# A change to a kernel

A Trainium2 kernel in Tile. Each change is traced through the code before it is run; then its result is given, and at the end why.

## The inputs

From the reference program:

~~~python
D_MODEL = 1024
BATCH = 1
SEQ = 2048
DEPTH = 1
GLA_HEADS = 4
GLA_DK = 64
GLA_DV = 128
GLA_GATE_RANK = 16
GLA_GATE_TAU = 16.0
GLA_CHUNK = 64
GLA_QK = GLA_HEADS * GLA_DK
GLA_V = GLA_HEADS * GLA_DV
ATTN_HEADS = 8
ATTN_HEAD_DIM = 64
ATTN_DIM = ATTN_HEADS * ATTN_HEAD_DIM
DILATED_PAIRS = ((128, 1), (512, 4), (2048, 16))
ATTN_BLOCK = 128
MIX_WIDTH = GLA_V + ATTN_DIM
IN_SPLITS = (GLA_QK, GLA_QK, GLA_V, GLA_V, GLA_GATE_RANK, ATTN_DIM, ATTN_DIM, ATTN_DIM)
IN_WIDTH = sum(IN_SPLITS)
D_FF = 2816
CONV_WIDTH = 3
N_MOD = 6
EPS = 1e-6
kernel_name = "hybrid_gla_dilated_attn_convffn_block"
_drawn_inputs = setup_inputs
def setup_inputs(seed: int = 0) -> dict:
    key = jax.random.key(seed)
    ks = jax.random.split(key, 17)
    f32 = jnp.float32
    L = DEPTH
    def nrm(k, shape, scale):
        return jax.random.normal(k, shape, f32) * scale
    return {
        "x": nrm(ks[0], (BATCH, SEQ, D_MODEL), 1.0),
        "c": nrm(ks[1], (BATCH, D_MODEL), 1.0),
        "w_ada": nrm(ks[2], (L, D_MODEL, N_MOD * D_MODEL), 0.5 * D_MODEL ** -0.5),
        "b_ada": nrm(ks[3], (L, N_MOD * D_MODEL), 0.02),
        "norm1_g": 1.0 + nrm(ks[4], (L, D_MODEL), 0.02),
        "w_in": nrm(ks[5], (L, D_MODEL, IN_WIDTH), D_MODEL ** -0.5),
        "gla_w_gate": nrm(ks[6], (L, GLA_GATE_RANK, GLA_QK), GLA_GATE_RANK ** -0.5),
        "gla_b_gate": nrm(ks[7], (L, GLA_QK), 0.02),
        "gla_norm_g": 1.0 + nrm(ks[8], (L, GLA_DV), 0.02),
        "q_norm_g": 1.0 + nrm(ks[9], (L, ATTN_HEAD_DIM), 0.02),
        "k_norm_g": 1.0 + nrm(ks[10], (L, ATTN_HEAD_DIM), 0.02),
        "w_out": nrm(ks[11], (L, MIX_WIDTH, D_MODEL), MIX_WIDTH ** -0.5),
        "norm2_g": 1.0 + nrm(ks[12], (L, D_MODEL), 0.02),
        "w_up": nrm(ks[13], (L, D_MODEL, 2 * D_FF), D_MODEL ** -0.5),
        "conv_w": nrm(ks[14], (L, CONV_WIDTH, 2 * D_FF), CONV_WIDTH ** -0.5),
        "conv_b": nrm(ks[15], (L, 2 * D_FF), 0.02),
        "w_down": nrm(ks[16], (L, D_FF, D_MODEL), D_FF ** -0.5),
    }
def setup_inputs(seed=0):
    import zlib
    import numpy as np
    out = dict(_drawn_inputs(seed))
    spreads = {}
    factors = {'norm1_g': 8.0,
     'gla_b_gate': 8.0,
     'gla_norm_g': 8.0,
     'q_norm_g': 8.0,
     'k_norm_g': 8.0,
     'norm2_g': 8.0,
     'conv_b': 8.0}
    for name, (base, spread) in spreads.items():
        noise = np.random.default_rng([zlib.crc32(name.encode()), seed]).standard_normal(out[name].shape)
        drawn = base * np.exp(spread * noise) if base else spread * noise
        out[name] = __import__('jax').numpy.asarray(drawn.astype(out[name].dtype))
    for name, factor in factors.items():
        out[name] = (out[name] * factor).astype(out[name].dtype)
    return out
~~~

## The kernel

This version passes the check below. Parts that the changes do not touch are left out, as marked.

~~~python
import math
from contextlib import ExitStack
import numpy as np
import concourse.bass as bass
import concourse.tile as tile
from concourse import mybir
from concourse.masks import make_identity
F32 = mybir.dt.float32
F32R = mybir.dt.float32r
U32 = mybir.dt.uint32
AF = mybir.ActivationFunctionType
ALU = mybir.AluOpType
# ... lines 13 to 15 left out
P = 128
T = 512
NCH = 4
KD = 8
NF = 22
EPS = 1e-6
BIG = 1e30
# ... lines 23 to 26 left out
ORDER = "W0 V0 q0 q1 q2 g0 q3 V1 q4 g1 q5 q6 g2 q7 g3 W1".split()
CONST_COLS = {}
TC = dict(schedule_with_timeline_sim=True)
# ... lines 30 to 43 stand in the diff
    j1, q1 = r1 // 4, r1 % 4
    j4, b4, l4 = p // 32, (p % 32) // 8, p % 8
    m = ((j1[:, None] == j4[None, :]) & (l1[:, None] == l4[None, :])).astype(np.float64)
    cols["x1"] = m
    cols["x4"] = m.T
# ... lines 49 to 56 stand in the diff
    off = 0
    arrs = []
    for n, a in cols.items():
        CONST_COLS[n] = (off, a.shape[1])
        off += a.shape[1]
        arrs.append(np.asarray(a, np.float32))
    return np.ascontiguousarray(np.concatenate(arrs, 1))
def mask_table():
    p = np.arange(P) % 32
    q = np.arange(32)
    ms = []
    for s in (16, 8, 4, 2, 1):
        same = p[:, None] // (2 * s) == q[None, :] // (2 * s)
        ms.append(same & (p[:, None] % (2 * s) < s) & (q[None, :] % (2 * s) >= s))
    return np.ascontiguousarray(np.concatenate(ms, 1).astype(np.uint32))
# ... lines 72 to 78 stand in the diff
    acc = 0.0
    done = object()
    for _ in b:
# ... lines 82 to 86 left out
    for _ in a:
# ... lines 88 to 91 left out
    for _ in b:
# ... lines 93 to 98 left out
    for _ in a:
# ... lines 100 to 103 left out
class K:
    def __init__(self, tc, A, ctx):
        self.tc, self.nc, self.A, self.ctx = tc, tc.nc, A, ctx
# ... lines 107 to 110 left out
        self.wlo = pool("wlo", 4)
        self.hp = pool("hp", 10)
# ... lines 113 to 116 left out
        self.at = pool("at", 1)
# ... lines 118 to 127 left out
    def C(self, name):
        o, n = CONST_COLS[name]
        return self.ct[:, o:o + n]
    def pa(self, name="psa"):
        return self.psa.tile([P, T], F32, name="psa")
# ... lines 133 to 137 left out
    def copy(self, out, in_):
        self.evac += 1
        if self.evac % 2:
            self.nc.scalar.copy(out, in_)
        else:
            self.nc.vector.tensor_copy(out, in_)
    def consts(self):
        nc, A = self.nc, self.A
# ... lines 146 to 148 left out
        self.mk = self.cload("masks", MASKS.shape, U32)
        self.halo = self.const.tile([P, 44, 2], F32, name="halo")
        raw = self.at.tile([P, T], F32, name="graw", tag="pt", bufs=5)
        self.gw = self.const.tile([96, 256], F32R, name="gw")
        self.tie(nc.vector.memset(raw[0:96, 0:256], 0.0), self.lastmm)
        for r in (0, 32, 64):
            self.loads.append(nc.sync.dma_start(raw[r:r + 16, 0:256], A["gla_w_gate"]))
            if r < 64:
                self.loads.append(nc.sync.dma_start(raw[r + 16:r + 17, 0:256], A["gla_b_gate"]))
        nc.vector.tensor_copy(self.gw, raw[0:96, 0:256])
        nc.vector.tensor_tensor(self.gw[32:64], raw[32:64, 0:256], self.gw[32:64].bitcast(F32), op=ALU.subtract)
        self.gB = self.cload("gla_norm_g", (P, P))
# ... lines 161 to 169 stand in the diff
        for i in range(2):
            t = self.const.tile([P, 4, P], F32, name=f"sbd{i}")
            nc.vector.memset(t, 0.0)
            self.sb.append(t)
    def scratch(self):
        d = lambda n, s: self.dr.tile(list(s), F32, name=n)
        self.D = []
        for c in range(NCH):
            self.D.append(dict(
                gq=d(f"gq{c}", [2, P, T]), gk=d(f"gk{c}", [2, P, T]), gv=d(f"gv{c}", [T, T]), rg=d(f"rg{c}", [T, T]),
                la=d(f"la{c}", [T, 256]),
                q=d(f"q{c}", [4, P, T]), qn=d(f"qn{c}", [4, P, T]), k=d(f"k{c}", [4, P, T]), kn=d(f"kn{c}", [4, P, T]), k4=d(f"k4{c}", [4, P, T]), v=d(f"v{c}", [4, T, P]),
                y=d(f"y{c}", [8, P, T]), x1=d(f"x1{c}", [8, P, T])))
    def wslot(self, src, n=1024):
        nc = self.nc
        raw = self.wraw.tile([P, 1088], F32, name="wraw")
# ... lines 186 to 188 left out
        hi = self.whi.tile([P, 1088], F32R, name="whi")
        lo = self.wlo.tile([P, 1088], F32R, name="wlo")
# ... lines 191 to 193 left out
    def wblock(self, src, k, m):
        hi, lo = self.wslot(src, k * m)
# ... lines 196 to 232 left out
    def weights(self, name, *idx, ahead=3):
# ... lines 234 to 236 left out
        key, w = self.wready[self.wpos]
# ... lines 238 to 241 left out
    def mm3(self, ps, ws, hs, first=True, shared=False):
# ... lines 243 to 249 left out
        self.hist.append((n, self.lastmm))
    def ada_setup(self):
        nc, c = self.nc, self.A["c"]
        self.cond = self.const.tile([P, 1024], F32, name="cond")
        nc.sync.dma_start(self.cond, bass.AP(tensor=c.tensor, offset=c.offset, ap=[[0, P], [1, 1024]]))
        tab = self.cload("tables", [P, sum(TABS)])
        o = np.cumsum((0,) + TABS)
        self.n1, self.n2, self.ba, self.qg, self.kg, cw, self.cb, qsc = (tab[:, o[i]:o[i + 1]] for i in range(len(TABS)))
        self.cw = cw.rearrange("p (a b) -> p a b", a=3)
        self.qgs = self.const.tile([P, 4], F32, name="qgs")
        self.kgs = self.const.tile([P, 1], F32, name="kgs")
        self.ones = self.const.tile([P, P], F32R, name="ones")
# ... lines 262 to 268 stand in the diff
        nc.vector.scalar_tensor_tensor(self.cond, th, 1.0, self.cond, op0=ALU.add, op1=ALU.mult)
        nc.vector.tensor_scalar(self.qgs, qsc, self.qg[:, 0:1], -0.5, op0=ALU.mult, op1=ALU.mult)
        nc.vector.tensor_scalar(self.kgs, self.kg, -0.5, None, op0=ALU.mult)
        self.mod = self.const.tile([P, 48], F32, name="mod")
        self.G1 = self.const.tile([P, KD], F32, name="G1")
        self.G2 = self.const.tile([P, KD], F32, name="G2")
    def tie(self, inst, to):
        self.tc.add_manual_dep(inst.ins, to.ins.name, mybir.DependencyInfo(mybir.DependencyClass.Sync, mybir.DependencyReason.DATA))
    def after(self, inst):
        self.tc.add_manual_dep(inst.ins, self.gate_ins.ins.name, mybir.DependencyInfo(mybir.DependencyClass.Sync, mybir.DependencyReason.DATA))
# ... lines 279 to 284 left out
    def ada_load(self, b, raws, q=None):
        n = 1024 // len(raws)
        for i, raw in enumerate(raws):
            (q or self.nc.sync).dma_start(raw, self.A["w_ada"][b][:, i * n:(i + 1) * n])
        return b, raws
# ... lines 290 to 292 left out
        for i, raw in enumerate(raws):
# ... lines 294 to 302 left out
    def ada_late(self):
        nc = self.nc
        parts = [(b, j) for i in (2, 4, 3, 5) for b in range(8 * i, 8 * i + KD) for j in range(2)]
        cols = lambda j: slice(j * T, (j + 1) * T)
        raws = []
        for n in range(len(parts) + 2):
            if n < len(parts):
                b, j = parts[n]
                raw = self.gp.tile([P, T], F32, name="wada", tag=("ghi", "glo")[j])
# ... lines 312 to 315 left out
            if n >= 2:
                b, j = parts[n - 2]
                raw, m = raws[n - 2], self.mod[:, b:b + 1]
                t = nc.vector.tensor_tensor_reduce(raw, raw, self.cond[:, cols(j)], 0.5, m if j else self.ba[:, b:b + 1], ALU.mult, ALU.add, m)
                self.tc.add_manual_dep(t.ins, self.lastmm.ins.name, mybir.DependencyInfo(mybir.DependencyClass.Sync, mybir.DependencyReason.DATA))
# ... lines 321 to 336 left out
    def norm_stats(self, src, step=False):
# ... lines 338 to 365 left out
        nc.scalar.activation(rstd, ms, AF.Ln, bias=self.eps)
        nc.scalar.activation(rstd, rstd, AF.Exp, scale=-0.5)
# ... lines 368 to 374 left out
    def norm_mod(self, src, rstd, G, sh, keep=False):
        return [self.norm_mod1(src(k), k, rstd, G, sh, keep) for k in range(KD)]
    def norm_mod1(self, x, k, rstd, G, sh, keep=False):
# ... lines 378 to 380 left out
        hi = self.hp.tile([P, T], F32R, name="hhi")
        nc.scalar.activation(hi, t, AF.Identity, bias=sh[:, k:k + 1])
        lo = self.hp.tile([P, T], F32R, name="hlo")
        nc.vector.scalar_tensor_tensor(lo, t, sh[:, k:k + 1], hi.bitcast(F32), op0=ALU.add, op1=ALU.subtract)
        return hi, lo
    def norm_mod0(self, x, k, rstd, G, sh):
        nc = self.nc
        nc.vector.scalar_tensor_tensor(x, x, G[:, k:k + 1], rstd, op0=ALU.mult, op1=ALU.mult)
        hi = self.hp.tile([P, T], F32R, name="hhi")
        nc.scalar.activation(x, x, AF.Identity, bias=sh[:, k:k + 1])
        nc.scalar.copy(hi, x)
        lo = self.hp.tile([P, T], F32R, name="hlo")
        nc.vector.tensor_tensor(lo, x, hi.bitcast(F32), op=ALU.subtract)
        return hi, lo
    def proj(self, c, hs, hook=None, done=()):
        nc, A, D = self.nc, self.A, self.D[c]
# ... lines 397 to 406 left out
        def qk(b):
# ... lines 408 to 414 left out
            raw = stage()
            nc.scalar.copy(raw, ps)
            ms = self.pa()
            nc.tensor.matmul(ms, self.blk, sh, start=True, stop=False)
            nc.tensor.matmul(ms, self.blk, sl, start=False, stop=True)
            nc.scalar.activation(sq, ms, AF.Ln, bias=self.eps)
            nc.scalar.activation(sq, sq, AF.Exp, scale=-0.5)
            self.newton(sq, ms, T)
            g = self.qgs[:, b:b + 1] if b < 4 else self.kgs[:, 0:1]
            nc.vector.scalar_tensor_tensor(o, raw, g, sq, op0=ALU.mult, op1=ALU.mult)
# ... lines 425 to 431 stand in the diff
                self.dq.dma_start(D["k4"][b % 4], o4)
                o16 = self.up.tile([P, T], F32, name="o16", tag="y1")
                nc.scalar.copy(o16.rearrange("p (r l) -> p r l", r=16), o.rearrange("p (l r) -> p r l", r=16))
                self.dq.dma_start(D["k"][b % 4], o16)
            yield
        def glaqk(b):
            s = stage()
            scale = 0.125 if b < 2 else 1.0
            if c == 0 and b < LEAD:
                nc.vector.tensor_tensor(s, done[b], self.rstd0, op=ALU.mult)
                nc.scalar.activation(s, s, AF.Identity, scale=scale, bias=self.shw[:, b:b + 1])
# ... lines 443 to 447 left out
        def wide(b):
            pss = [self.pg() for _ in range(4)]
            for j in range(4):
                w = self.weights("w_tokw", b, j)
                order = [(i, s) for i in range(2) for s in range(4)]
                if j == 3:
                    order.sort(key=lambda x: x[1])
                for i, s in order:
                    h, l = hs[2 * j + i]
                    tk = slice(s * P, (s + 1) * P)
                    self.mm3(pss[s], [(h[:, tk], l[:, tk])], w[i:i + 1], i == 0 and j == 0, True)
                if j < 3:
                    yield
            for s in range(4):
                off = b and put_off
                st = stage("y0" if off else None)
                if b:
                    r = stage("y1" if off else None)
                    nc.scalar.activation(st, pss[s], AF.Tanh, scale=0.5)
                    nc.scalar.copy(r, pss[s])
                    nc.vector.scalar_tensor_tensor(st, st, 1.0, r, op0=ALU.add, op1=ALU.mult)
                    heads = lambda t: t.rearrange("p (a n) -> p a n", a=4)
                    nc.vector.scalar_tensor_tensor(heads(st), heads(st), 0.5, self.gB[:, None, :].to_broadcast([P, 4, P]), op0=ALU.mult, op1=ALU.mult)
                else:
                    nc.scalar.copy(st, pss[s])
                self.dq.dma_start(D["rg" if b else "gv"][s * P:(s + 1) * P, :], st)
            if b == 1 and hook:
                hook()
            yield
        def av(b):
            n = 256 if b else 272
            w = self.weights(f"w_av{b}", 0) + self.weights(f"w_av{b}", 1, ahead=2)
            if b:
                pss = [self.pg() for _ in range(2)]
# ... lines 482 to 519 left out
    def gate(self, c, gl):
        nc = self.nc
        pt = self.pa()
        for s in range(4):
            nc.tensor.transpose(pt[0:16, s * P:(s + 1) * P], gl[:, s], self.C("id"))
# ... lines 525 to 531 left out
        for a in range(2):
# ... lines 533 to 535 left out
            if a == 0:
                self.tie(nc.scalar.preload_act_table_set("natural_log_exp_and_others"), mm)
            t = self.up.tile([P, T], F32, name="gt", tag="y1")
            nc.scalar.activation(t, ps, AF.Abs)
            nc.scalar.activation(t, t, AF.Exp, scale=-1.0)
            nc.scalar.activation(t, t, AF.Ln, bias=1.0)
# ... lines 542 to 544 left out
        for a, t in enumerate(ts):
            st = nc.sync.dma_start(self.D[c]["la"].rearrange("(a s p) n -> a p s n", a=2, s=2, p=P)[a], t.rearrange("p (s n) -> p s n", s=2))
            self.tie(st, self.lastmm)
# ... lines 548 to 554 stand in the diff
        la = t2("s16", 2)
        pr = lambda t: t.rearrange("p (h n) -> p h n", h=2)
# ... lines 557 to 565 stand in the diff
        ps = self.pa()
        for h in range(2):
            for s in range(2):
                for l in (lh, ll):
                    nc.tensor.matmul(ps[:, h * 256 + s * P:h * 256 + (s + 1) * P], l[:, s * 256 + h * P:s * 256 + (h + 1) * P], self.tri, start=l is lh, stop=l is ll)
# ... lines 571 to 573 left out
        off = []
        def scores(pair):
            for e in range(2):
                sp = self.pa()
                R = slice(64 * e, 64 * e + 64)
                for o, (kh, qh, lvl) in zip((0, 256), pair):
                    m, w = {64: ([0], 64), 32: ([0, 64], 32)}.get(lvl, ([0, 32, 64, 96], 32))
                    for n in range(4):
                        for j in m:
                            k0 = n * P + j
                            q0 = k0 + (w if lvl >= 32 else 0)
                            nc.tensor.matmul(sp[j:j + w, o + n * w:o + (n + 1) * w], kh[R, k0:k0 + w], qh[R, q0:q0 + w], start=True, stop=True)
                for o, (kh, qh, lvl) in zip((0, 256), pair):
                    src = sp[:, o:o + P].rearrange("p (n q) -> p n q", q=32)
                    if lvl == 64:
                        off.append(sp[:, o:o + 256])
                    elif lvl == 32:
                        for j in (0, 64):
                            nc.scalar.copy(a32[j:j + 32, e], src[j:j + 32])
                    elif lvl:
                        i = (16, 8, 4, 2, 1).index(lvl)
                        nc.vector.copy_predicated(av[:, e], self.mk[:, i * 32:(i + 1) * 32][:, None, :].to_broadcast([P, 4, 32]), src)
                    else:
                        nc.vector.tensor_tensor(av[:, e], src, self.C("id32")[:, None, :].to_broadcast([P, 4, 32]), op=ALU.mult)
# ... lines 598 to 608 left out
        first = (gk, gq, 0)
# ... lines 610 to 621 left out
        b4 = b.rearrange("p (n t) -> p n t", n=4)
        nc.vector.tensor_tensor(el.rearrange("p (n t) -> p n t", n=4), b4, b4[:, :, P - 1:P].to_broadcast([P, 4, P]), op=ALU.subtract)
        nc.scalar.activation(el, el, AF.Exp, scale=-1.0)
        nc.vector.tensor_tensor(el, gk, el, op=ALU.mult)
        for s in range(2):
            sb = self.sb[s]
            part = lambda t, j: t[j:j + 32].rearrange("p e (h s) q -> p e h s q", s=2)[:, :, :, s]
# ... lines 629 to 636 left out
        ps = self.pa()
        for i in range(4):
            nc.tensor.transpose(ps[:, i * P:(i + 1) * P], el[:, i * P:(i + 1) * P], self.C("id"))
# ... lines 640 to 642 left out
        ss = self.at.tile([P, 2, 4], F32, name="gss", bufs=2)
        jk = t2("pt", 5)
        os = []
        for s in range(2):
# ... lines 647 to 657 left out
            for hd in range(4):
                h, e = hd // 2, hd % 2
                r = slice(64 * e, 64 * e + 64)
                last = h * 256 + s * P + P - 1
                nc.vector.scalar_tensor_tensor(self.st[r, hd], self.st[r, hd], eb[r, last:last + 1], up[r, h * P:(h + 1) * P], op0=ALU.mult, op1=ALU.add)
            for hd in range(4):
                nc.scalar.activation(jk[:, hd * P:(hd + 1) * P], o[:, hd * P:(hd + 1) * P], AF.Square, accum_out=ss[:, s, hd:hd + 1])
            os.append(o)
            yield
        nc.scalar.activation(ss, ss, AF.Ln, bias=self.eps, scale=1.0 / P)
        nc.scalar.activation(ss, ss, AF.Exp, scale=-0.5)
        ys = []
# ... lines 670 to 676 stand in the diff
            ps = self.pa()
            for hd in range(4):
                nc.tensor.transpose(ps[:, hd * P:(hd + 1) * P], ys[s][:, hd * P:(hd + 1) * P], self.C("id"))
            st = t2("stage", 2)
            self.copy(st, ps)
            nc.sync.dma_start(D["y"][0:4].rearrange("h p n -> p h n")[:, :, (2 * a + s) * P:(2 * a + s + 1) * P], st.rearrange("p (h n) -> p h n", h=4))
        yield
    def attn_first(self, c, hp):
        nc, D = self.nc, self.D
        kt = self.at.tile([P, NCH, T], F32, name="kt", bufs=2)
        for i in range(c + 1):
            nc.sync.dma_start(kt[:, i], D[i]["k"][hp])
        qf = self.at.tile([P, T], F32, name="qf", tag="stage", bufs=2)
        nc.sync.dma_start(qf, D[c]["q"][hp])
        return kt, qf
    def attn(self, c, hp, ready):
        nc, D = self.nc, self.D
        nk = 32 * (c + 1)
        kt, qf = ready.pop() if ready else self.attn_first(c, hp)
        qn = self.at.tile([P, T], F32, name="qn", tag="pt", bufs=5)
        nc.sync.dma_start(qn, D[c]["qn"][hp])
        kw = self.at.tile([P, 13 * P], F32, name="kw", tag="kt", bufs=2)
        k4 = kw[:, 0:8 * P].rearrange("p (r w m) -> p r w m", r=4, w=2)
        k1 = kw[:, 8 * P:]
        for w in range(0 if c else 1, 2):
            nc.sync.dma_start(k4[:, :, w], D[c - 1 + w]["k4"][hp].rearrange("p (r m) -> p r m", r=4))
# ... lines 703 to 712 stand in the diff
        s16 = [self.at.tile([P, T], F32, name="s16", bufs=2) for _ in range(2)]
# ... lines 714 to 730 stand in the diff
            nc.scalar.activation(t[:, lo:hi], t[:, lo:hi], AF.Exp, bias=nm[:, hh, g, i:i + 1], scale=2.0 ** -(h + 1), accum_out=dn[:, hh, g, i:i + 1])
# ... lines 732 to 742 stand in the diff
                for i in range(4):
                    soft(*part(hh, i))
        pss = [self.pa(), self.pa()]
        for r4 in range(4):
# ... lines 747 to 753 stand in the diff
        v16 = self.at.tile([P, 16, P], F32, name="v16", tag="kt", bufs=2)
# ... lines 755 to 775 stand in the diff
        x4 = [P, 4, 4, 4]
        xm = self.at.tile(x4, F32, name="xm", bufs=2)
        nc.vector.tensor_tensor(xm, mv[:, :, None, :].to_broadcast(x4), self.C("s1")[:, None, :, None].to_broadcast(x4), op=ALU.mult)
# ... lines 779 to 787 stand in the diff
        nc.vector.tensor_tensor(f, mx, M[:, :, None, :].to_broadcast([P, 2, 3, 4]), op=ALU.subtract)
        nc.vector.tensor_tensor(f, f, slp, op=ALU.mult)
        nc.scalar.activation(f, f, AF.Exp)
        nc.vector.tensor_tensor(dn, dn, f, op=ALU.mult)
        nc.vector.tensor_reduce(M, dn.rearrange("p h g r -> p h r g"), AX.X, ALU.add)
        nc.vector.reciprocal(M, M)
        nc.vector.tensor_tensor(f, f, M[:, :, None, :].to_broadcast([P, 2, 3, 4]), op=ALU.mult)
        x2 = [P, 2, 4, 4]
# ... lines 796 to 846 stand in the diff
        for r4 in range(4):
            nc.tensor.transpose(O16[:, r4 * P:(r4 + 1) * P], acc[:, r4 * P:(r4 + 1) * P], self.C("id"))
        st = self.at.tile([P, T], F32, name="stage", bufs=2)
        nc.scalar.copy(st.rearrange("p (l j r) -> p r j l", j=4, r=4), O16.rearrange("p (r j l) -> p r j l", r=4, j=4))
        nc.vector.tensor_tensor(st.rearrange("p (l r) -> p r l", r=16), O.rearrange("p (r l) -> p r l", r=16), st.rearrange("p (l r) -> p r l", r=16), op=ALU.add)
        nc.sync.dma_start(D[c]["y"][4 + hp], st)
# ... lines 853 to 857 left out
        for hp in range(4):
            yield from self.attn(c, hp, ready)
    def outproj(self, c):
        nc, A = self.nc, self.A
        hs = []
        for k in range(KD):
# ... lines 864 to 866 left out
            if c or k > 5:
                hi, lo = (self.hp.tile([P, T], F32R, name=n) for n in ("hhi", "hlo"))
            elif k == 5:
                hi, lo = (self.up.tile([P, T], F32R, name=n, tag=n) for n in ("y0", "y1"))
            else:
                hi, lo = (self.gp.tile([P, T], F32R, name=n, tag=n) for n in ("ghi", "glo"))
# ... lines 873 to 885 left out
    def ffn(self, c):
        nc, A = self.nc, self.A
# ... lines 888 to 890 left out
        for gi, grp in enumerate(groups + [None]):
            gs = []
            if grp is not None:
                for f in grp:
# ... lines 895 to 910 left out
                    th = self.up.tile([P, T], F32, name="th", bufs=1)
# ... lines 912 to 926 left out
    def down(self, c, gj, pgs):
        nc, A = self.nc, self.A
        n = len(pgs)
        cols = 1024 // n
        defer = c < NCH - 1
        for q in range(1024 // cols):
            w = self.weights("w_down", gj * 4 + q)
            for cc in range(cols // P):
# ... lines 935 to 943 left out
                if gj == 5:
                    self.dq.dma_start(A["outT"][c, cb], x1)
                elif gj == 4 and defer:
                    self.dq.dma_start(self.D[c]["x1"][cb], x1)
                yield
    def run(self):
# ... lines 950 to 952 left out
        self.planned = False
        self.held = []
        nc = self.nc
# ... lines 956 to 974 stand in the diff
                nc.sync.dma_start(ws[k], self.A["w_ch"][FIRST[k]])
            rows.append((scale, self.ada_load(k, raws)))
        done = {b: self.pg() for b in FIRST}
# ... lines 978 to 980 left out
        sqs = [self.tmp.tile([P, T], F32, name="sq", bufs=3) for _ in range(5, KD)]
# ... lines 982 to 1003 left out
        ps = self.pa()
# ... lines 1005 to 1010 left out
        def src(c):
# ... lines 1012 to 1040 left out
        for _ in range(27):
# ... lines 1042 to 1046 left out
        for _ in chain(self.outproj(3), self.ffn(3)):
            pass
def pack_blocks(w, cols):
    Kk, N = w.shape
    return w.reshape(Kk // P, P, N // cols, cols).transpose(2, 1, 0, 3).reshape(N // cols, P, (Kk // P) * cols)
def pack_down(w):
# ... lines 1053 to 1056 left out
    return np.concatenate(out)
def pack_tok(x):
    return x.T.reshape(KD, P, NCH, T).transpose(2, 0, 1, 3)
def colv(v):
    return v.reshape(-1, P).T
def layout(x, c, w_ada, b_ada, norm1_g, w_in, gla_w_gate, gla_b_gate, gla_norm_g, q_norm_g, k_norm_g, w_out, norm2_g, w_up, conv_w, conv_b, w_down):
    w = w_in[0]
    wide = lambda a: a.reshape(4, 2, P, T).transpose(0, 2, 1, 3).reshape(4, P, 2 * T)
    half = lambda a, n: pack_blocks(a, n).reshape(-1, P, 2, 4 * n).transpose(0, 2, 1, 3)
# ... lines 1066 to 1072 stand in the diff
        w_av1=half(w[:, 2832:3088], 256)[0],
        w_tokw=np.stack([wide(w[:, 512:1024]), wide(w[:, 1024:1536])]),
        w_ch=pack_blocks(np.concatenate([w[:, 0:512], w[:, 1552:2576]], 1), P),
        gla_w_gate=gla_w_gate[0], gla_b_gate=gla_b_gate, gla_norm_g=np.broadcast_to(gla_norm_g.reshape(1, P), (P, P)),
        w_out=pack_blocks(w_out[0], P), w_up=pack_blocks(w_up[0], P), w_down=pack_down(w_down[0]),
    )
    return {n: np.ascontiguousarray(a) for n, a in arrs.items()}
def kernel(**inputs):
    import concourse.bacc as _bacc
    from concourse.bass_utils import run_bass_kernel_spmd as _run
    arrs = layout(**{n: np.asarray(a) for n, a in inputs.items()})
    nc = _bacc.Bacc("TRN2", target_bir_lowering=False, num_devices=1, dynamic_dma_scratch_size=4096)
    A = {n: nc.dram_tensor(f"in_{n}_dram", a.shape, mybir.dt.from_np(a.dtype), kind="ExternalInput").ap() for n, a in arrs.items()}
    A["outT"] = nc.dram_tensor("out_0_dram", (NCH, KD, P, T), F32, kind="ExternalOutput").ap()
# ... lines 1087 to 1092 left out
~~~

## The check

Each version is built for the chip and then run in the instruction-level simulator with its race detector on. The run must end, and the outputs must be finite and agree with the reference within bounds. A version can fail by a data race, a semaphore race, a deadlock, NaN or inf, wrong values, a read of memory that it has not written, or a refusal by the build. The simulator fills memory that was never written with NaN and refuses most reads of bytes that still belong to an earlier tile. Tile gives a tile its slot at its first write; tiles of one tag take their slots in the order in which the code first writes them, while other ready work may be reordered; a deadlock over slots is found when the kernel is built. The race detector takes semaphore waits and drains, with what follows from them, as order. Queue order serves between TensorE's matmuls and transposes, except in the row-tile case below; on another engine it does not order a compute instruction's write after an earlier compute instruction's read, whatever the distance. It also counts as data races, when nothing orders them, two engines on one PSUM bank and 32-partition quadrant, reads included; two matmuls from different row tiles of one tiling mode into one bank and quadrant; and two Pool instructions in which different Q7 cores both read or both write the same 16 partitions, the cores being counted from each operand's start partition. A wait on an engine's compute instruction covers its earlier compute instructions. Most reads of SBUF or PSUM bytes last written under another tensor's name are refused, padding included.

## Change 1, to the kernel above

~~~diff
--- before.py
+++ after.py
@@ -30,14 +30,17 @@
 def const_table():
     cols = {}
     p = np.arange(P)
-    t1 = p
-    t4 = 4 * (p % 32) + p // 32
+    half = p // 64
     def win(t, d):
-        rel = np.concatenate([t[:, None] + P - t[None, :], t[:, None] - t[None, :]], 1).astype(np.float64)
-        return np.where((rel >= 0) & (rel <= P), -d * rel, -BIG)
-    cols["b1"] = win(t1, 1)
-    rel4 = t4[:, None] + P - np.arange(2 * P)[None, :]
-    cols["b4"] = np.where((rel4 >= 0) & (rel4 <= P), -4.0 * rel4, -BIG)
+        far = np.where(half == 0, -P, 64)[:, None] + np.arange(64)[None, :]
+        mid = np.broadcast_to(np.arange(-64, 64)[None, :], (P, P))
+        rel = t[:, None] - np.concatenate([far, mid, far], 1)
+        b = np.where((rel >= 0) & (rel <= P), -float(d) * rel, -BIG)
+        return np.concatenate([b, np.where(half[:, None] == 0, -BIG, b[:, 0:64])], 1)
+    cols["b1"] = win(p, 1)
+    cols["b4"] = win(p, 4)
+    cols["h4"] = ((32 * (p % 4) + p // 4)[:, None] == p[None, :]).astype(np.float64)
+    cols["p4"] = cols["h4"].T
     rel = (p % 32)[:, None] + 96 - np.arange(P)[None, :]
     cols["b16"] = np.where(rel >= 0, -16.0 * rel, -BIG)
     r1, l1 = p % 16, p // 16
@@ -49,8 +52,6 @@
     cols["s1"] = (q1[:, None] == np.arange(4)[None, :]).astype(np.float64)
     cols["s4"] = (b4[:, None] == np.arange(4)[None, :]).astype(np.float64)
     cols["id"] = np.eye(P)
-    cols["blk"] = (p[:, None] // 64 == p[None, :] // 64) / 64.0
-    cols["tri"] = (p[:, None] <= p[None, :]) / 16.0
     cols["id32"] = ((p % 32)[:, None] == np.arange(32)[None, :]).astype(np.float64)
     slope = np.array([2.0 ** -(h + 1) for h in range(8)])
     cols["slp"] = np.broadcast_to(np.repeat(slope, 12)[None, :], (P, 96))
@@ -72,7 +73,13 @@
 def scale_table():
     h = 2 * np.arange(4)[None, :] + np.arange(P)[:, None] // 64
     return 0.125 * 2.0 ** (h + 1.0)
+def sum_table():
+    p = np.arange(P)
+    blk = (p[:, None] // 64 == p[None, :] // 64) / 64.0
+    tri = (p[:, None] <= p[None, :]) / 16.0
+    return np.ascontiguousarray(np.concatenate([blk, tri], 1).astype(np.float32))
 CONSTS = const_table()
+SUMS = sum_table()
 MASKS = mask_table()
 TABS = (KD, KD, 48, 1, 1, 132, 44, 4)
 def beside(a, na, b, nb):
@@ -161,9 +168,11 @@
         for ld in self.loads[n0:]:
             self.after(ld)
         self.blk = self.const.tile([P, P], F32R, name="blk")
-        self.tie(nc.vector.tensor_copy(self.blk, self.C("blk")), self.lastmm)
         self.tri = self.const.tile([P, P], F32R, name="tri")
-        self.tie(nc.vector.tensor_copy(self.tri, self.C("tri")), self.lastmm)
+        sums = self.at.tile([P, T], F32, name="sums", tag="pt", bufs=5)
+        self.after(nc.sync.dma_start(sums[:, 0:2 * P], A["sums"]))
+        for i, t in enumerate((self.blk, self.tri)):
+            self.tie(nc.vector.tensor_copy(t, sums[:, i * P:(i + 1) * P]), self.lastmm)
         self.st = self.const.tile([P, 4, P], F32, name="state")
         nc.vector.memset(self.st, 0.0)
         self.sb = []
@@ -262,7 +271,7 @@
         nc.vector.memset(self.ones.bitcast(F32), 1.0 / 1024)
         self.eps = self.const.tile([P, 1], F32, name="eps")
         nc.vector.memset(self.eps, EPS)
-        th = self.at.tile([P, 1024], F32, name="big", bufs=4)
+        th = self.at.tile([P, 1024], F32, name="th", tag="v4", bufs=1)
         tanh = nc.scalar.activation(th, self.cond, AF.Tanh, scale=0.5)
         pre = nc.scalar.preload_act_table_set("natural_log_exp_and_others")
         self.tc.add_manual_dep(pre.ins, tanh.ins.name, mybir.DependencyInfo(mybir.DependencyClass.Sync, mybir.DependencyReason.DATA))
@@ -425,7 +434,7 @@
             o4 = self.up.tile([P, T], F32, name="o4", tag="y0")
             self.dq.dma_start(D["qn" if b < 4 else "kn"][b % 4], o)
             if b < 4:
-                nc.vector.tensor_copy(o4.rearrange("p (r j l) -> p r j l", r=4, j=4), o.rearrange("p (l j r) -> p r j l", j=4, r=4))
+                nc.vector.tensor_copy(o4.rearrange("p (r m) -> p r m", r=4), o.rearrange("p (m r) -> p r m", r=4))
                 self.dq.dma_start(D["q"][b], o4)
             else:
                 nc.vector.tensor_copy(o4.rearrange("p (r m) -> p r m", r=4), o.rearrange("p (m r) -> p r m", r=4))
@@ -548,7 +557,6 @@
     def gla(self, c, a):
         nc, D = self.nc, self.D[c]
         t2 = lambda name, bufs=1: self.at.tile([P, T], F32, name=name, tag=name, bufs=bufs)
-        big = lambda: self.at.tile([P, 1024], F32, name="big", bufs=4)
         tk = slice(a * 256, a * 256 + 256)
         gt = self.at.tile([P, NCH, T], F32, name="kt", bufs=2)
         gq, gk, b, acc = (gt[:, i] for i in range(4))
@@ -557,9 +565,11 @@
         nc.sync.dma_start(pr(la), D["la"].rearrange("(a s p) n -> a p s n", a=2, s=2, p=P)[a])
         nc.sync.dma_start(pr(gq), D["gq"].rearrange("h p n -> p h n")[:, :, tk])
         nc.sync.dma_start(pr(gk), D["gk"].rearrange("h p n -> p h n")[:, :, tk])
-        gv, rg = big(), big()
-        for t, n in ((gv, "gv"), (rg, "rg")):
-            nc.sync.dma_start(t.rearrange("p (s n) -> p s n", s=2), D[n].rearrange("(a s p) n -> a p s n", a=2, s=2, p=P)[a])
+        gx = self.at.tile([P, 1536], F32, name="sx", bufs=2)
+        gv, rg = gx[:, 0:1024], [gx[:, 1024:1536], self.at.tile([P, T], F32, name="rg1", bufs=2)]
+        nc.sync.dma_start(gv.rearrange("p (s n) -> p s n", s=2), D["gv"].rearrange("(a s p) n -> a p s n", a=2, s=2, p=P)[a])
+        for i in range(2):
+            nc.sync.dma_start(rg[i], D["rg"][(2 * a + i) * P:(2 * a + i + 1) * P])
         lh, ll = (self.at.tile([P, T], F32R, name=n, tag="pt", bufs=5) for n in ("lh", "ll"))
         nc.scalar.copy(lh, la)
         nc.vector.tensor_tensor(ll, la, lh.bitcast(F32), op=ALU.subtract)
@@ -670,7 +680,7 @@
         for s in range(2):
             y = t2("pt", 5)
             for hd in range(4):
-                nc.vector.scalar_tensor_tensor(y[:, hd * P:(hd + 1) * P], os[s][:, hd * P:(hd + 1) * P], ss[:, s, hd:hd + 1], rg[:, s * T + hd * P:s * T + (hd + 1) * P], op0=ALU.mult, op1=ALU.mult)
+                nc.vector.scalar_tensor_tensor(y[:, hd * P:(hd + 1) * P], os[s][:, hd * P:(hd + 1) * P], ss[:, s, hd:hd + 1], rg[s][:, hd * P:(hd + 1) * P], op0=ALU.mult, op1=ALU.mult)
             ys.append(y)
         yield
         for s in range(2):
@@ -703,10 +713,21 @@
         if c:
             nc.sync.dma_start(k1[:, 0:P], D[c - 1]["kn"][hp][:, 3 * P:4 * P])
         nc.sync.dma_start(k1[:, P:], D[c]["kn"][hp])
-        v1 = self.at.tile([P, 5, P], F32, name="v1", bufs=1)
-        for b in range(-1 if c else 0, 4):
-            src = (D[c]["v"][hp, b * P:(b + 1) * P] if b >= 0 else D[c - 1]["v"][hp, 3 * P:4 * P])
-            nc.sync.dma_start(v1[:, b + 1], src)
+        v1 = self.at.tile([P, 8, P], F32, name="v1", bufs=1)
+        m1, f1 = v1[:, 0:4], v1[:, 4:8].rearrange("p i (h n) -> p i h n", h=2)
+        vc, vp = D[c]["v"][hp], D[c - 1]["v"][hp] if c else None
+        if c:
+            nc.sync.dma_start(m1[0:64, 0], vp[448:512])
+            nc.sync.dma_start(m1[64:P, 0], vc[0:64])
+        else:
+            nc.sync.dma_start(m1[:, 0], vc[0:P])
+        nc.sync.dma_start(m1[:, 1:4], vc[64:448].rearrange("(b p) n -> p b n", p=P))
+        for R, N in ((slice(0, 64), slice(0, 64)), (slice(64, P), slice(64, P))):
+            b = vc.rearrange("(b h p) n -> h p b n", h=2, p=64)[:, :, :, N]
+            nc.sync.dma_start(f1[R, 1:4, 0], b[0][:, 0:3])
+            nc.sync.dma_start(f1[R, 0 if c else 1:4, 1], b[1][:, 0 if c else 1:4])
+            if c:
+                nc.sync.dma_start(f1[R, 0, 0], vp[384:448, N])
         yield
         md = self.at.tile([P, 2, 2, 3, 4], F32, name="md", bufs=2)
         mx, dn = md[:, 0], md[:, 1]
@@ -714,17 +735,30 @@
         sg = lambda t, r4: t.rearrange("p (j r l) -> p r j l", j=4, r=4)[:, r4]
         s1 = lambda t, b: t.rearrange("p (r l) -> p l r", r=16)[:, 8 * b:8 * b + 8]
         H = [slice(0, 64), slice(64, P)]
-        def scores(q, key, z0, bias, outs, g):
+        def scores(q, key, first, bias, out, g):
             ps = [[self.pa(), self.pa()] for _ in range(2)]
-            at = lambda i, hh, z: ps[i // 2][hh][:, i % 2 * 256 + z:(i % 2 + 1) * 256]
+            at = lambda i, hh, z, n: ps[i // 2][hh][:, i % 2 * 256 + z:i % 2 * 256 + z + n]
             for i in range(4):
-                z = z0(i)
+                for z in range(2):
+                    for hh in range(2):
+                        if first(i):
+                            runs = ((0, P, 0),)
+                        elif hh == z:
+                            runs = ((64, P, 64 * hh), (192 * z, 64, P - P * hh))
+                        else:
+                            runs = ((64 * z, 192, 0),)
+                        for k0, n, o in runs:
+                            nc.tensor.matmul(at(i, hh, o, n)[H[z]], q(H[hh], i, z), key(H[hh], i, k0, n), start=True, stop=True, skip_group_check=True)
+            for i in range(4):
                 for hh in range(2):
-                    nc.tensor.matmul(at(i, hh, z), q[H[hh], i * P:(i + 1) * P], key(H[hh], i, z), start=True, stop=True, skip_group_check=True)
-            for i in range(4):
-                z = z0(i)
-                for hh in range(2):
-                    TTR(outs[hh][:, i, z:], at(i, hh, z), bias[:, z:], mx[:, hh, g, i:i + 1])
+                    lo, n = span(i, hh, first)
+                    o, b = out[:, i, lo:lo + n], bias[:, 64 - 64 * hh:256 - 64 * hh]
+                    a = at(i, hh, 0, n)
+                    if first(i):
+                        o, a = (t.rearrange("p (a n) -> p a n", a=2) for t in (o, a))
+                        b = bias.rearrange("p (a n) -> p a n", n=64)[:, 2::2]
+                    TTR(o, a, b, mx[:, hh, g, i:i + 1])
+        span = lambda i, hh, first: (256 * hh, P) if first(i) else (192 * hh, 192)
         TTR = lambda out, i0, i1, acc: nc.vector.tensor_tensor_reduce(out, i0, i1, 1.0, -3.0e38, ALU.add, ALU.max, acc)
         def soft(t, hh, g, i, lo, hi):
             h = 2 * hp + hh
@@ -732,11 +766,16 @@
         nm = self.at.tile([P, 2, 3, 4], F32, name="nm", bufs=2)
         slp = self.C("slp")[:, 24 * hp:24 * hp + 24].rearrange("p (a g i) -> p a g i", a=2, g=3)
         def turn(n, b0, part, to):
-            for hh in range(2):
-                ps = self.pa()
-                for i in range(b0, 4):
-                    nc.tensor.transpose(ps[:n, i * P:(i + 1) * P], part(S[hh], i), self.C("id"))
-                self.copy(to(S[hh]), ps[:n, b0 * P:].rearrange("p (r n) -> p r n", n=P))
+            ps = self.pa()
+            for i in range(b0, 4):
+                nc.tensor.transpose(ps[:n, i * P:(i + 1) * P], part(i), self.C("id"))
+            self.copy(to, ps[:n, b0 * P:].rearrange("p (r n) -> p r n", n=P))
+        def turns(t, first):
+            for k in range(3):
+                n = slice(k * P, (k + 1) * P)
+                b0 = sum(map(first, range(4))) if k == 1 else 0
+                if b0 < 4:
+                    turn(P, b0, lambda i: t[:, i, n], t[:, b0:, n])
         def exps(g, part):
             nc.vector.scalar_tensor_tensor(nm[:, :, g], mx[:, :, g], -1.0, slp[:, :, g], op0=ALU.mult, op1=ALU.mult)
             for hh in range(2):
@@ -747,7 +786,7 @@
             for j in range(4):
                 for hh in range(2):
                     r = 4 * j + r4
-                    nc.tensor.matmul(pss[hh][32 * j:32 * j + 32, r4 * nk:(r4 + 1) * nk], qf[H[hh], 32 * (4 * r4 + j):32 * (4 * r4 + j) + 32], kt[H[hh], 0:c + 1, 32 * r:32 * r + 32], start=True, stop=True, skip_group_check=True)
+                    nc.tensor.matmul(pss[hh][32 * j:32 * j + 32, r4 * nk:(r4 + 1) * nk], qf[H[hh], P * r4 + j:P * (r4 + 1):4], kt[H[hh], 0:c + 1, 32 * r:32 * r + 32], start=True, stop=True, skip_group_check=True)
         for hh in range(2):
             for r4 in range(4):
                 TTR(s16[hh][:, r4 * nk:(r4 + 1) * nk], pss[hh][:, r4 * nk:(r4 + 1) * nk], self.C("b16")[:, P - nk:P], mx[:, hh, 0, r4:r4 + 1])
@@ -755,21 +794,31 @@
         for i in range(c + 1):
             nc.sync.dma_start(v16[32 * i:32 * i + 32], D[i]["v"][hp].rearrange("(l r) n -> l r n", r=16))
         yield
-        s4 = [self.at.tile([P, 4, 256], F32, name="big", bufs=4) for _ in range(2)]
-        sn = [self.at.tile([P, 4, 256], F32, name="big", bufs=4) for _ in range(2)]
-        z4 = lambda i: 0 if c else P
-        z1 = lambda i: 0 if (c or i) else P
-        scores(qf, lambda R, r, z: k4[R, r].rearrange("p w m -> p (w m)")[:, z:], z4, self.C("b4"), s4, 1)
+        s4, sn = (self.at.tile([P, 4, 384], F32, name="sx", bufs=2) for _ in range(2))
+        z4 = lambda i: not c
+        z1 = lambda i: not (c or i)
+        off = lambda first, i: P if first(i) else 0
+        scores(lambda R, r, z: qf[R, r * P + 64 * z:r * P + 64 * z + 64],
+               lambda R, r, k0, n: k4[R, r].rearrange("p w m -> p (w m)")[:, k0 + off(z4, r):k0 + off(z4, r) + n], z4, self.C("b4"), s4, 1)
         exps(0, lambda hh, i: (s16[hh], hh, 0, i, i * nk, (i + 1) * nk))
         yield
-        scores(qn, lambda R, b, z: k1[R, b * P + z:b * P + 256], z1, self.C("b1"), sn, 2)
-        exps(1, lambda hh, i: (s4[hh][:, i], hh, 1, i, z4(i), 256))
-        S = [(s16[hh], s4[hh], sn[hh]) for hh in range(2)]
-        v4 = self.at.tile([P, 2, 4, P], F32, name="v4", bufs=1)
-        for w in range(2 if c else 1):
-            nc.sync.dma_start(v4[:, 1 - w], D[c - w]["v"][hp].rearrange("(m r) n -> m r n", r=4))
-        yield
-        exps(2, lambda hh, i: (sn[hh][:, i], hh, 2, i, z1(i), 256))
+        scores(lambda R, b, z: qn[R, b * P + 64 * z:b * P + 64 * z + 64],
+               lambda R, b, k0, n: k1[R, b * P + k0 + off(z1, b):b * P + k0 + off(z1, b) + n], z1, self.C("b1"), sn, 2)
+        ends = lambda i, hh, first: (lambda lo, n: (lo, lo + n))(*span(i, hh, first))
+        exps(1, lambda hh, i: (s4[:, i], hh, 1, i, *ends(i, hh, z4)))
+        v4 = self.at.tile([P, 8, P], F32, name="v4", bufs=1)
+        m4, f4 = v4[:, 0:4], v4[:, 4:8].rearrange("p i (h n) -> p i h n", h=2)
+        by4 = lambda v: v.rearrange("(m r) n -> m r n", r=4)
+        if c:
+            nc.sync.dma_start(m4[0:64], by4(vp)[64:P])
+            nc.sync.dma_start(m4[64:P], by4(vc)[0:64])
+            for R, N in ((slice(0, 64), slice(0, 64)), (slice(64, P), slice(64, P))):
+                nc.sync.dma_start(f4[R, :, 0], by4(vp)[0:64, :, N])
+                nc.sync.dma_start(f4[R, :, 1], by4(vc)[64:P, :, N])
+        else:
+            nc.sync.dma_start(m4, by4(vc))
+        yield
+        exps(2, lambda hh, i: (sn[:, i], hh, 2, i, *ends(i, hh, z1)))
         if hp < 3:
             ready.append(self.attn_first(c, hp + 1))
         mv = md.rearrange("p q h g r -> p (q h) g r")[:, :, 2]
@@ -779,9 +828,12 @@
         yield
         ps = self.pa()
         nc.tensor.matmul(ps[:, 0:64], self.C("x1"), xm.rearrange("p a r b -> p (a r b)"), start=True, stop=True)
+        m4d = md.rearrange("p q h g r -> p (q h) g r")[:, :, 1]
+        nc.tensor.matmul(ps[:, 64:80], self.C("h4"), m4d, start=True, stop=True, skip_group_check=True)
         xm = self.at.tile(x4, F32, name="xm", bufs=2)
         nc.vector.tensor_tensor(xm, ps[:, 0:64].rearrange("p (a r b) -> p a r b", r=4, b=4), self.C("s4")[:, None, None, :].to_broadcast(x4), op=ALU.mult)
         nc.vector.tensor_reduce(mv, xm, AX.X, ALU.add)
+        nc.vector.tensor_copy(m4d, ps[:, 64:80].rearrange("p (a r) -> p a r", r=4))
         M = self.at.tile([P, 2, 4], F32, name="M", bufs=2)
         nc.vector.tensor_reduce(M, mx.rearrange("p h g r -> p h r g"), AX.X, ALU.max)
         f = self.at.tile([P, 2, 3, 4], F32, name="f", bufs=2)
@@ -796,51 +848,55 @@
         xm = self.at.tile(x4, F32, name="xm", bufs=2)[:, 0:2]
         nc.vector.tensor_tensor(xm, f[:, :, 2][:, :, None, :].to_broadcast(x2), self.C("s4")[:, None, :, None].to_broadcast(x2), op=ALU.mult)
         for hh in range(2):
-            for i in range(4):
-                z = 0 if c else P
-                nc.vector.tensor_scalar(s4[hh][:, i, z:], s4[hh][:, i, z:], f[:, hh, 1, i:i + 1], None, op0=ALU.mult)
-        turn(nk, 0, lambda t, i: t[0][:, i * nk:(i + 1) * nk], lambda t: t[0][:nk].rearrange("p (r n) -> p r n", n=P))
+            turn(nk, 0, lambda i: s16[hh][:, i * nk:(i + 1) * nk], s16[hh][:nk].rearrange("p (r n) -> p r n", n=P))
         yield
         ps = self.pa()
         nc.tensor.matmul(ps[:, 0:32], self.C("x4"), xm.rearrange("p a b r -> p (a b r)"), start=True, stop=True)
+        nc.tensor.matmul(ps[:, 32:40], self.C("p4"), f[:, :, 1], start=True, stop=True, skip_group_check=True)
+        nc.vector.tensor_copy(f[:, :, 1], ps[:, 32:40].rearrange("p (a r) -> p a r", r=4))
+        def scale(t, g, first):
+            for hh in range(2):
+                for i in range(4):
+                    lo, hi = ends(i, hh, first)
+                    nc.vector.tensor_scalar(t[:, i, lo:hi], t[:, i, lo:hi], f[:, hh, g, i:i + 1], None, op0=ALU.mult)
+        scale(s4, 1, z4)
         xm = self.at.tile(x4, F32, name="xm", bufs=2)[:, 0:2]
         nc.vector.tensor_tensor(xm, ps[:, 0:32].rearrange("p (a b r) -> p a b r", b=4, r=4), self.C("s1")[:, None, None, :].to_broadcast(x2), op=ALU.mult)
         nc.vector.tensor_reduce(f[:, :, 2], xm, AX.X, ALU.add)
-        for hh in range(2):
-            for i in range(4):
-                z = 0 if (c or i) else P
-                nc.vector.tensor_scalar(sn[hh][:, i, z:], sn[hh][:, i, z:], f[:, hh, 2, i:i + 1], None, op0=ALU.mult)
+        scale(sn, 2, z1)
         def weigh(out, g):
             t = self.at.tile([P, T], F32, name="pt", tag="pt", bufs=5)
             v = lambda t: t.rearrange("p (r h n) -> p r h n", r=4, h=2)
             nc.vector.tensor_tensor(v(t), v(out), f[:, :, g].rearrange("p h r -> p r h")[:, :, :, None].to_broadcast([P, 4, 2, 64]), op=ALU.mult)
             return t
         cols = lambda r4, hh: slice((2 * r4 + hh) * 64, (2 * r4 + hh + 1) * 64)
-        for z in (P, 0) if c else (P,):
-            turn(P, 0, lambda t, i: t[1][:, i, z:z + P], lambda t: t[1][:, :, z:z + P])
-        yield
-        for z in (P, 0):
-            b0 = 0 if (c or z) else 1
-            turn(P, b0, lambda t, i: t[2][:, i, z:z + P], lambda t: t[2][:, b0:, z:z + P])
+        turns(s4, z4)
+        yield
+        turns(sn, z1)
         yield
         O16 = self.pa()
         for hh in range(2):
             for r4 in range(4):
                 for j in range(4):
-                    nc.tensor.matmul(O16[32 * j:32 * j + 32, cols(r4, hh)], S[hh][0][:nk, r4 * P + 32 * j:r4 * P + 32 * j + 32], v16[:nk, 4 * j + r4, H[hh]], start=True, stop=True, skip_group_check=True)
+                    nc.tensor.matmul(O16[32 * j:32 * j + 32, cols(r4, hh)], s16[hh][:nk, r4 * P + 32 * j:r4 * P + 32 * j + 32], v16[:nk, 4 * j + r4, H[hh]], start=True, stop=True, skip_group_check=True)
         O = self.pa()
         first = [True, True]
         def add(hh, out, lhsT, rhs):
             nc.tensor.matmul(out, lhsT, rhs, start=first[hh], stop=False, skip_group_check=True)
             first[hh] = False
-        for z in (P, 0) if c else (P,):
-            for r4 in range(4):
-                for hh in range(2):
-                    add(hh, sg(O[H[hh]], r4), v4[:, z // P, r4, H[hh]], S[hh][1][:, r4, z:z + P])
-        for z in (P, 0):
-            for b in range(0 if (c or z) else 1, 4):
-                for hh in range(2):
-                    add(hh, s1(O[H[hh]], b), v1[:, b + z // P, H[hh]], S[hh][2][:, b, z:z + P])
+        o4 = lambda hh, r4: O[H[hh]].rearrange("p (j r h l) -> p r h l j", j=4, r=4, h=2)[:, r4]
+        o1 = lambda hh, b: O[H[hh]].rearrange("p (r b h l) -> p b h l r", r=16, b=4, h=2)[:, b]
+        for o, t, vm in ((o4, s4, m4), (o1, sn, m1)):
+            for i in range(4):
+                for z in range(2):
+                    for hh in range(2):
+                        add(hh, o(hh, i)[:, z], vm[:, i, H[hh]], t[:, i, 256 * hh + 64 * z:256 * hh + 64 * z + 64])
+        for o, t, vf, only in ((o4, s4, f4, z4), (o1, sn, f1, z1)):
+            for i in range(4):
+                for z in range(2):
+                    for hh in range(2):
+                        if not only(i):
+                            add(hh, o(hh, i)[:, z], vf[H[hh], i, z], t[H[hh], i, P + 64 * z:P + 64 * z + 64])
         acc = weigh(O16, 0)
         yield
         O16 = self.pa()
@@ -956,19 +1012,18 @@
         two = self.at.tile([P, 2048], F32, name="w0", tag="kt", bufs=2)
         ring = self.at.tile([P, 2048], F32, name="ring", tag="kt", bufs=2)
         ws, rows = [two[:, 0:1024], two[:, 1024:2048]], []
-        wide = lambda: self.at.tile([P, 1024], F32, name="wada", tag="big", bufs=4)
+        sx = lambda: self.at.tile([P, 1536], F32, name="sx", bufs=2)
+        s0, s1 = sx(), sx()
+        homes = [[s0[:, 0:1024]], [s1[:, 0:1024]], [self.at.tile([P, T], F32, name="rg1", bufs=2) for _ in range(2)], [s0[:, 1024:], s1[:, 1024:]],
+                 [ring[:, 0:1024]], [ring[:, 1024:]], [self.at.tile([P, 1024], F32, name="wada", tag="v4", bufs=1)], [self.wlo.tile([P, 1088], F32, name="wlo")[:, 0:1024]]]
         for k in range(KD):
-            if k < 4:
-                raw = wide()
-            else:
-                raw = ring[:, (k - 4) * 1024:(k - 3) * 1024] if k < 6 else self.at.tile([P, 1024], F32, name="wada", tag="v4", bufs=1) if k < 7 else self.wlo.tile([P, 1088], F32, name="wlo")[:, 0:1024]
-            scale = self.ada_load(KD + k, [raw], nc.gpsimd if k < 2 else None)
+            scale = self.ada_load(KD + k, homes[k], nc.gpsimd if k < 2 else None)
             if k == 0:
                 xs = self.load_x(0)
             if k < 5:
                 raws = [self.gp.tile([P, T], F32, name="wada", tag=t) for t in ("ghi", "glo")]
             else:
-                raws = [wide() if k < 7 else self.wlo.tile([P, 1088], F32, name="wlo")[:, 0:1024]]
+                raws = [sx()[:, 0:1024] if k < 7 else self.wlo.tile([P, 1088], F32, name="wlo")[:, 0:1024]]
             if k < len(FIRST):
                 if k > 1:
                     ws.append(self.whi.tile([P, 1088], F32, name="whi")[:, 0:1024])
@@ -1066,7 +1121,7 @@
     twice = lambda a: np.concatenate([a, a])[:, None]
     tabs = np.concatenate([colv(norm1_g[0]), colv(norm2_g[0]), colv(b_ada[0]), twice(q_norm_g[0]), twice(k_norm_g[0]), conv_w[0].reshape(3, 44, P).transpose(2, 0, 1).reshape(P, 132), colv(conv_b[0]), scale_table()], 1).astype(np.float32)
     arrs = dict(
-        consts=CONSTS, masks=MASKS,
+        consts=CONSTS, masks=MASKS, sums=SUMS,
         xT=pack_tok(x[0]), c=c[0], tables=tabs,
         w_ada=w_ada[0].T.reshape(48, P, 1024),
         w_av0=half(np.concatenate([w[:, 2576:2832], w[:, 1536:1552]], 1), 272)[0],
~~~

### Trace

1. The diff, hunk by hunk.
 - `const_table`: `b1` and `b4` become 320 columns; `h4` and `p4` (128 each) enter; `blk` and `tri` leave.
 - `sum_table`: new DRAM input `sums` [128,256], staged in a `pt` tile.
 - `ada_setup`: `th` moves from `big` to `v4`.
 - Head q store: order (r j l) becomes (r m).
 - `gla`: `gv` and half of `rg` share one `sx` tile; the other half is `rg1`.
 - `attn`: `v1` becomes [P,8,P] (`m1`, `f1`); `scores` uses 64-query halves; `s4`, `sn` become one [P,4,384] tile each; new `turns`, `span`, `ends`; `m4`, `f4`; two permutation matmuls; new PV loops.
 - `run`: adaLN rows move from `big` into `sx`, `rg1`, `v4`.

2. Bias table. `far` is keys -128..-65 for half 0 and 64..127 for half 1; `mid` is -64..63. Columns are far, mid, far, then a block that is -BIG for half 0 and keys 64..127 for half 1. A half-0 query needs keys -128..63 and a half-1 query keys -64..127, which is 192 each. All are present.

3. Do the score matmuls land where the bias expects? `k0` is key + 128. The slice `bias[:, 64 - 64 * hh:256 - 64 * hh]` gives mid,far for hh=0 and far,mid for hh=1.
 - hh=0,z=0: runs (64,128,0) and (0,64,128): mid at 0, far at 128.
 - hh=1,z=1: (64,128,64) and (192,64,0): far at 0, mid at 64.
 - hh=1,z=0: (0,192,0): far, mid.
 - hh=0,z=1: (64,192,0): keys -64..127, mid, far.
 All four agree. For `first(i)`, keys 0..127 sit at columns 0..127 and bias blocks `2::2` of five are blocks 2 and 4: keys 0..63, and keys 64..127 masked for half 0. That agrees too.

4. PSUM in `scores`. The operands start at H[hh], so hh is the row tile, and the bank is `ps[i // 2][hh]`. Could two row tiles meet in one bank and quadrant? No: each bank takes only one hh; z only picks the output partitions. Every column read by `TTR` is written for both z. Each `start=True` clears bits, not data, as the Trainium skill's PSUM page says, and nothing here accumulates.

5. Key offsets. With c=0, b=0, `off` adds 128, so k1[128:256] is read, which the current-chunk load writes. With b=3, the end is 3*128+256 = 640, the width of `k1`. For c=0, `k4` half 0 is unwritten, and all four i are first, so only 128..255 is read.

6. The q layout. Position r*128+m now means token 4m+r. The 16-dilation product wants tokens 16l+4j+r4, so m=4l+j; `qf[H[hh], P * r4 + j:P * (r4 + 1):4]` gives l=0..31. For j=3, r4=0: 3,7,...,127, 32 entries. The partitions of s16 stay 32j+l.

7. Statistics of g=1 now sit on partition m=4l+j, the others being unified on 32j+l. `h4[m, 32*(m%4)+m//4]=1`, so as the stationary operand it puts row m on 32j+l. `p4` is its transpose and returns f to m. `exps(1)` reads `nm` before the change of order; `dn` and `mx` of g=1 are all written by then. `M` and the normalised f are taken in the common order, and `p4` reads f after the last multiply. `scale(s4, 1, z4)` follows the copy back. The new columns 64:80 and 32:40 of `ps` are disjoint from the older ones, and Tile's tracking orders the VectorE reads behind the matmuls on the bank.

8. Transposes. Tile columns: hh=0 holds mid at 0..127 and far at 128..191; hh=1 holds far at 192..255 and mid at 256..383. Blocks 0 and 2 become mid for each head. Block 1 becomes far, with rows 0..63 for hh=0 and 64..127 for hh=1. With c=0, `s4` block 1 is never written: `b0 = 4` skips it. For `sn`, b0=1 skips i=0 only. `ends` for a first i are (0,128) and (256,384), so scaling and exp avoid the gap. No unwritten read.

9. V operands. `m1[:,0]` is the last 64 tokens of the previous chunk and the first 64 of this one; `m1[:,3]` is tokens 320..447, which is block 3 at -64..63. `f1[R,1:4,0]` is the first half of blocks 0..2; `f1[R,0,0]` is 384..447 of the previous chunk; `f1[R,i,1]` is the second half of block i. Columns N equal H[hh] on rows H[hh], as `vf[H[hh], i, z]` reads. `m4` and `f4` follow the same rule per class. For c=0, `only` skips every unwritten `f1[:,0]` and all of `f4`.

10. Output maps. `o4`: column (4j+r)*32+16h+l, iterated l then j; a query 64z+4l+j has l index 16z+l. It matches. `o1`: column r*32+8b+4h+l; a query 64z+16l+r matches.

11. Accumulation in `O`. `first[hh]` starts each head once, clearing the bank over that head's quadrants; mid of `s4` then overwrites every column once, and mid of `sn` and far add. Do far products from row tiles 0 and 64 share a quadrant? Head hh writes partitions H[hh] only, so row tile 0 has quadrants 0-1 and row tile 64 has 2-3. Mid uses K=128, another tiling mode. This closes.

12. Slots. `s0` must outlive rows 0 and 3, `s1` rows 1 and 3; the third and fourth `sx()` at k=5 and 6 wait for these. The loads of rows 0 to 4 come earlier in the code, so nothing printed makes row 3 need row 5's load. `th` on `v4` precedes the k=6 load, and its reader is the `cond` update. `homes[3]` has two 512-wide parts, which `n = 1024 // len(raws)` fits. The consuming loop of `run` is left out.

13. `gla` takes one `sx` and one `rg1`; `attn` takes two `sx`. A hold cycle would need the two to interleave in code; lines 853 to 857 are left out, and they already share `s16` and `kt`, so the new tag adds no other direction in what is printed. `rg[s]` is read for s=0,1, each wholly loaded.

14. `sums` is written on columns 0..255 before the copies read exactly these; the `pt` tag has five slots and `graw` is the only earlier one printed here. `blk` and `tri` keep their values.

15. Space. `big` was 4*4 KiB; `sx` plus `rg1` is 12+4 KiB, equal. `v1` grows 1.5 KiB and the constants 128 columns, 0.5 KiB. The total cannot be formed from the printed lines.

16. Forecast: no fault is found. The riskiest new access is the unwritten middle block of `s4` and `sn` at c=0, closed by `b0 = sum(map(first, range(4))) if k == 1 else 0` and `if not only(i)`. What remains is the 2 KiB growth and the slot order in unseen lines.

Verdict before the run: it passes the check (chance of passing: 77 in 100).

### Result

The version passed the check.

## Why change 1 passed

A near version read memory that it had not written, or went out of bounds:

~~~text
RuntimeError: Attempt to read data for psum tensor psa_4204 (id: 126) accessed memory that's potentially conflicting with
  - psa_4094 (line 139, 
~~~

From that version to this one:

~~~diff
--- before.py
+++ after.py
@@ -743,5 +743,5 @@
                     for hh in range(2):
                         if first(i):
-                            runs = ((0, P, P),)
+                            runs = ((0, P, 0),)
                         elif hh == z:
                             runs = ((64, P, 64 * hh), (192 * z, 64, P - P * hh))
~~~

The place that the near version broke is a block with no earlier keys, where `first(i)` holds and only 128 keys exist. The matmul's output column is the third number of the run: `runs = ((0, P, 0),)` makes `at(i, hh, o, n)` cover columns 0 to 127 of each 256-column half of the bank. The reader uses `a = at(i, hh, 0, n)` with n = 128 from `span`, so it takes the same 0 to 127, for both z halves of the partitions.

The near version had `((0, P, P),)`. Its matmuls wrote columns 128 to 255, while the read stayed at 0 to 127. Those PSUM bytes had not been written under the new tile's name and still belonged to an older one, which matches "psum tensor psa_4204" conflicting with "psa_4094". The message prints no reading instruction; likely it is this `TTR`.

The deciding rule comes from the check and the message: most reads of SBUF or PSUM bytes last written under another tensor's name are refused, as this one of PSUM was. The code supplies the matching columns. For other blocks the runs fill columns 0 to 191, the 192 that `span` names.

On a chip. No chip run of this version is shown, and a pass in the simulator leaves that open.

The trace in hindsight. The forecast was right. Steps 3 and 4 decided it: "keys 0..127 sit at columns 0..127" and "Every column read by `TTR` is written for both z" are exactly what the near version breaks. Step 16 ranked a different access as riskiest, the unwritten middle block, though the scores columns had already been closed.

One detail of step 1 proves false: no row moves from `big` into `v4`, since row 6 was loaded into a `v4` tile before the change too; only `th` moves there. It does not bear on the verdict. Recounted: five 64-column bias blocks make 320; 3*128+256 = 640; `sx` 12 KiB plus `rg1` 4 KiB equals the former 16 KiB; growth is 1.5 plus 0.5 KiB.

Steps 12, 13 and 15 rested partly on left-out lines; the pass settles their doubts about slot order and space for this build.

To carry over. When a change repacks the score columns of a PSUM tile, compare, for each special case such as the first block, the column offset that the matmul writes with the offset and width that the VectorE read takes.
